# A change to a kernel

A Trainium2 kernel in raw Bass. Each change is traced through the code before it is run; then its result is given, and at the end why.

## The inputs

From the reference program:

~~~python
D_MODEL = 1024
BATCH = 1
SEQ = 512
DEPTH = 1
MEM_LEN = 256
HEAD_DIM = 64
ATTN_WIDTH = D_MODEL // 2
N_Q_HEADS = ATTN_WIDTH // HEAD_DIM
N_KV_HEADS = N_Q_HEADS // 4
Q_PER_KV = N_Q_HEADS // N_KV_HEADS
WINDOW = 128
BLOCK = 128
CONV_CH = D_MODEL // 4
CONV_WIDTH = 31
MEM_WIDTH = D_MODEL // 4
N_MEM_HEADS = MEM_WIDTH // HEAD_DIM
MIX_WIDTH = ATTN_WIDTH + CONV_CH + MEM_WIDTH
ROPE_THETA = 500000.0
ROPE_DIM = HEAD_DIM // 4
D_FF = 256 * math.ceil(8 * D_MODEL / 3 / 256)
EPS = 1e-6
Q_COLS = N_Q_HEADS * HEAD_DIM
KV_COLS = N_KV_HEADS * HEAD_DIM
GLU_COLS = 2 * CONV_CH
MQ_COLS = N_MEM_HEADS * HEAD_DIM
IN_COLS = Q_COLS + 2 * KV_COLS + GLU_COLS + MQ_COLS
SPLITS = [Q_COLS, Q_COLS + KV_COLS, Q_COLS + 2 * KV_COLS, Q_COLS + 2 * KV_COLS + GLU_COLS]
DEPTH_2 = 2
N_MIXERS = 2
N_HEADS = 16
N_KV_HEADS_2 = 4
GROUP = N_HEADS // N_KV_HEADS_2
IDX_HEADS = 8
IDX_DIM = 64
TOPK_MAX = 256
Q_BLOCK = 128
ROPE_THETA_2 = 10000.0
CONV_WIDTH_2 = 3
NORM_EPS = 1e-6
def setup_inputs(seed=0):
    out = dict(first_inputs(seed))
    for name, value in second_inputs(seed + 1).items():
        if name != "x":
            out[name + "_2"] = value
    return out
def setup_inputs(seed=0):
    import zlib
    import numpy as np
    out = dict(_drawn_inputs(seed))
    spreads = {}
    factors = {'g_q': 7.972,
     'g_k': 7.877,
     'sinks': 64.0,
     'b_dw': 3.859,
     'g_conv_ln': 2.918,
     'b_conv_ln': 8.0,
     'g_mem': 8.0,
     'g_mq': 8.0,
     'g_mk': 8.0,
     'norm1_g_2': 4.602,
     'norm2_g_2': 7.299,
     'attn_q_norm_g_2': 8.0,
     'attn_k_norm_g_2': 8.0,
     'idx_k_ln_g_2': 8.0,
     'idx_k_ln_b_2': 8.0}
    for name, (base, spread) in spreads.items():
        noise = np.random.default_rng([zlib.crc32(name.encode()), seed]).standard_normal(out[name].shape)
        drawn = base * np.exp(spread * noise) if base else spread * noise
        out[name] = __import__('jax').numpy.asarray(drawn.astype(out[name].dtype))
    for name, factor in factors.items():
        out[name] = (out[name] * factor).astype(out[name].dtype)
    return out
~~~

## The kernel

This version passes the check below. Parts that the changes do not touch are left out, as marked.

~~~python
import numpy as np
import concourse.bass as bass
from concourse import mybir
F32 = mybir.dt.float32
F32R = mybir.dt.float32r
BF16 = mybir.dt.bfloat16
I32 = mybir.dt.int32
ALU = mybir.AluOpType
ACT = mybir.ActivationFunctionType
AX = mybir.AxisListType
T = 512
NF = 22
NEG = -1.0e30
FLOOR = -3.0e38
KB = 1024
# ... lines 16 to 38 left out
    def matmul(self, out, lhsT, rhs, start, stop):
        n = _free(rhs)
        self.columns = n * lhsT.shape[0] / 128
        return (0.417 if lhsT.dtype == F32R else 1.67) * n + 2
    def transpose(self, out, in_, ident):
        self.columns = 128
        return 54.0
    def activation(self, out, in_, func, bias=0.0, scale=1.0, accum_out=None):
        t = 93 + 0.834 * _free(in_)
        for k in (bias, scale):
            if type(k) is not float:
                t += 93
        return t + (93 if accum_out is not None else 0)
    def tensor_tensor(self, out, in0, in1, op):
        if self.kind == "gp":
            if op == ALU.pow:
                return 630 + 160.0 * _free(in0)
            return 150 + 2.11 * _free(in0)
        return 69 + 1.042 * _free(in0)
    def scalar_tensor_tensor(self, out, in0, scalar, in1, op0, op1):
        return 69 + 1.042 * _free(in0) + (0 if type(scalar) is float else 61)
# ... lines 60 to 85 left out
        self.before = line.last.get(thread)
# ... lines 87 to 98 left out
        self.was, self.board.thread = self.board.thread, self.name
# ... lines 100 to 110 left out
class Line:
# ... lines 112 to 118 left out
    def wait(self, *marks):
        _flat(marks, self.held.setdefault(self.thread(), []))
# ... lines 121 to 128 left out
    def do(self, make, *marks):
        return self.add(make, marks, self.sem, 1)
    def go(self, make, *marks):
        self.add(make, marks, None, 0)
    def dma(self, slot, out, in_, *marks):
        return self.add(lambda e: e.dma_start(out, in_), marks, slot.sem, 16)
    def emit(self, engine):
        seen = {}
        for op in self.order:
# ... lines 138 to 143 left out
            if op.sem is not None:
# ... lines 145 to 155 left out
def arrange(board, slack=100.0):
# ... lines 157 to 185 left out
    while left:
# ... lines 187 to 219 left out
        if op.sem is not None:
# ... lines 221 to 241 left out
def two_blocks(nc, d, out_t, stage=99, dbg=None):
# ... lines 243 to 245 left out
    dv = Line(board, nc.alloc_semaphore("dv"), "dv")
    ac = Line(board, nc.alloc_semaphore("ac"), "ac")
    gp = Line(board, nc.alloc_semaphore("gp"), "gp")
    sp = Line(board, nc.alloc_semaphore("sp"), "sp")
    on = lambda name: Thread(board, name)
    base = (nc.sbuf_base + 63) // 64 * 64
    top = [base]
    def keep(name, shape, dtype):
        n = 4
        for s in shape[1:]:
            n *= s
        at = top[0]
        top[0] += (n + 63) // 64 * 64
        return nc.alloc_sbuf_tensor_at("s_" + name, shape, dtype, offset=at)
    X = keep("x", [128, 8, T], F32)
    n_at = top[0]
    NH = keep("nh", [128, 8, T], F32R)
    NL = keep("nl", [128, 8, T], F32R)
    arena = top[0]
    HH = keep("hh", [128, NF, T], F32R)
    HL = keep("hl", [128, NF, T], F32R)
    NRAW, NSPLIT = 4, 3
    RAW = [keep(f"raw{i}", [128, 1024], F32) for i in range(NRAW)]
    WH = [keep(f"wh{i}", [128, 1024], F32R) for i in range(NSPLIT)]
    WL = [keep(f"wl{i}", [128, 1024], F32R) for i in range(NSPLIT)]
# ... lines 271 to 277 stand in the diff
    MOD = keep("mod", [128, 96], F32)
    ones = keep("ones", [128, 1], F32)
    half = keep("mhalf", [128, 64], F32)
# ... lines 281 to 285 left out
    SS = keep("ss", [128, 80], F32)
    RR = keep("rr", [128, 80], F32)
    small = keep("small", [128, 3, 40], F32)
    newt = keep("newt", [128, 32], F32)
# ... lines 290 to 295 left out
    assert top[0] <= 229344, top[0]
    print('left', 229344 - top[0])
    def vec(name, a=0, n=1):
        s = VEC[name][0] + a
        return V[:, s:s + n]
    ident = C[:, 0:128]
    def at(name, shape, dtype, offset):
        return nc.alloc_sbuf_tensor_at("s_" + name, shape, dtype, offset=offset)
    PS = nc.alloc_psum_tensor("ps", [128, 8, 512], F32)
    free = [[] for _ in range(8)]
    def slot(name):
        return Slot(nc.alloc_semaphore(name))
    m_v = sp.dma(slot("io_v"), V[:, :], d["vec"])
# ... lines 309 to 371 left out
    def prep(number):
        with on("w"):
            split_to(number)
    def split_to(number):
        while len(w_ready) <= number and st["prep"] < len(stream):
# ... lines 377 to 386 left out
            else:
# ... lines 388 to 390 left out
                m1 = ac.do(lambda e, raw=raw, s=s, n=n: e.activation(WH[s][:, 0:n], raw[:, 0:n], ACT.Copy),
                           raw_mark[i], was)
                m2 = lo_on["e"].do(lambda e, raw=raw, s=s, n=n: e.tensor_tensor(
                    WL[s][:, 0:n], raw[:, 0:n], f32r(WH[s][:, 0:n]), ALU.subtract), raw_mark[i], m1, was)
# ... lines 395 to 403 left out
    def mm3(out, a, b, start, stop, mark=False):
        ah, al = a
        bh, bl = b
# ... lines 407 to 412 stand in the diff
    m_ones = dv.do(lambda e: e.memset(ones[:, :], 1.0))
    m_half = dv.do(lambda e: e.memset(half[:, :], -0.5))
# ... lines 415 to 426 left out
    class Norm:
# ... lines 428 to 431 left out
        def add(self, m, mark, src=None):
            src = X[:, m, :] if src is None else src
            if m == 0:
                self.acc = ac.do(lambda e: e.activation(ACC[:, :], src, ACT.Square), mark, *acc_free)
                return
            i, t, was = tt.take()
            sq = ac.do(lambda e: e.activation(t[:, :], src, ACT.Square), mark, was)
# ... lines 439 to 444 left out
        def early(self):
            pe.wait(self.acc, m_ones, free[6])
            for b in range(4):
                pe.go(lambda e, b=b: e.matmul(PS[:, 6, b:b + 1], ACC[:, b * 128:(b + 1) * 128], ones[:, :],
                                              start=b == 0, stop=False))
            self.begun = True
        def finish(self, eps=1e-6, scale=1.0 / 1024):
# ... lines 452 to 463 left out
    acc_free = []
    rc_free = []
    rb_free = []
    rb_reads = []
    def spread(mark):
        pe.wait(mark, m_c, free[7])
# ... lines 470 to 476 left out
        free[7] = [m2]
# ... lines 478 to 485 left out
    n_free = []
    h_free = [[]]
    def project(w, bank, xin, rhs_pair, nk=8, beside=None):
        i, wh, wl, marks = w
        pe.wait(marks, free[bank])
        for k in range(nk):
            pe.wait(xin[k])
# ... lines 493 to 500 left out
    def project2(banks, xin):
        units = [take(NSPLIT - 1), take(NSPLIT - 2)]
        for (i, wh, wl, marks), bank in zip(units, banks):
            pe.wait(marks, free[bank])
        for k in range(8):
            pe.wait(xin[k])
# ... lines 507 to 513 left out
    def ffn(xin, post, rmark_fn, tail, norm, beside={}):
        rmark = None
        hm = []
        was = h_free[0]
# ... lines 518 to 557 left out
        for m in range(8):
            bank = 4 + m % 2
            for a, b in ((0, 8), (8, 15), (15, 22)):
                i, wh, wl, marks = take()
                pe.wait(marks, free[bank])
                for k in range(a, b):
                    pe.wait(hm[k])
# ... lines 565 to 628 left out
    def rope(x, C, S, nf, mark, tables, q=None):
# ... lines 630 to 632 left out
        for k in x.shape[1:]:
            n *= k
        if len(x.shape) == 4:
            form = dict(h=x.shape[2], f=x.shape[3])
            v1 = t1[:, 0:n].rearrange("p (b h f) -> p b h f", **form)
            v2 = t2[:, 0:n].rearrange("p (b h f) -> p b h f", **form)
            f = lambda t: t.unsqueeze(2).to_broadcast([128, x.shape[1], x.shape[2], t.shape[2]])
        else:
            v1 = t1[:, 0:n].rearrange("p (h f) -> p h f", f=x.shape[2])
            v2 = t2[:, 0:n].rearrange("p (h f) -> p h f", f=x.shape[2])
            f = lambda t: t.unsqueeze(1).to_broadcast([128, x.shape[1], t.shape[1]])
        lo, hi = slice(0, nf), slice(nf, 2 * nf)
        a = (q or dv).do(lambda e: e.tensor_tensor(v1, x, f(C), ALU.mult), mark, tables, w1)
        b = dv.do(lambda e: e.tensor_tensor(v2[..., lo], x[..., hi], f(S[..., lo]), ALU.mult), mark, tables, w2)
        c = dv.do(lambda e: e.tensor_tensor(v2[..., hi], x[..., lo], f(S[..., hi]), ALU.mult), mark, tables, w2)
# ... lines 648 to 651 left out
    def rsqrt(y, x, t, *marks, between=lambda: None):
        yi, xi = y.bitcast(I32), x.bitcast(I32)
        a = dv.do(lambda e: e.tensor_scalar(yi, xi, 1, None, ALU.logical_shift_right), *marks)
        a = dv.do(lambda e: e.tensor_scalar(yi, yi, -1.0, float(0x5F3759DF), ALU.mult, ALU.add), a)
        for _ in range(3):
            between()
            a = dv.do(lambda e: e.tensor_tensor(t, y, y, ALU.mult), a)
            between()
            a = dv.do(lambda e: e.scalar_tensor_tensor(t, t, -0.5, x, ALU.mult, ALU.mult), a)
            between()
            a = dv.do(lambda e: e.scalar_tensor_tensor(y, t, 1.5, y, ALU.add, ALU.mult), a)
        return a
    def head_sums(x, ss, n, mark):
        squares, sums = [], []
        for a in range(0, n, 8):
# ... lines 667 to 670 left out
            s = dv.do(lambda e, a=a, k=k, t=t: e.tensor_reduce(
                ss[:, a:a + k], t[:, 0:k * 64].rearrange("p (h f) -> p h f", f=64), AX.X, ALU.add), sq)
            tt.give(i, s)
# ... lines 674 to 689 stand in the diff
            b = dv.do(lambda e: e.tensor_tensor(lo, src, f32r(hi), ALU.subtract), a, was)
        else:
            a = ac.do(lambda e: e.activation(hi, src, ACT.Copy, scale=scale), mark, was)
            b = dv.do(lambda e: e.scalar_tensor_tensor(lo, src, scale, f32r(hi), ALU.mult, ALU.subtract), a, was)
        if bank is not None:
            free[bank] = [b]
        return [a, b]
# ... lines 697 to 710 left out
    def tables1():
        R = ROPE1
        m = angles(0, 8, C[:, 384:392], R[0], R[1])
        m_rope1.extend([m, with_gain(8, R[0], R[1], vec("gq_r", 0, 16), R[2], R[3], m),
                        with_gain(8, R[0], R[1], vec("gk_r", 0, 16), R[4], R[5], m)])
    def tables2():
        R = ROPE2
        m = angles(1, 32, C[:, 392:424], R[0], R[1])
        m_rope2.extend([m, with_gain(32, R[0], R[1], vec("gq2", 0, 64), R[2], R[3], m),
                        with_gain(32, R[0], R[1], vec("gk2", 0, 64), R[4], R[5], m)])
    ffn(list(xin), True, nn.finish, tail1(n2, "g_mix"), n2, {3: tables1, 6: tables2})
    norm = n2
    def finish():
# ... lines 724 to 726 left out
        sp.wait(ends)
# ... lines 728 to 746 left out
    def softmax_rows(P, heads, nk, read, bias, den, rd, marks, extra=None):
        pm = []
        for h in heads:
            pm.append(ac.do(lambda e, h=h: e.activation(P[:, h, nk], read(h)[0], ACT.Exp, bias=bias[:, h:h + 1],
                                                        accum_out=den[:, h:h + 1], **read(h)[1]), marks))
        return pm
    def normalise(P, heads, nk, rd, mark):
        return [gp.do(lambda e, h=h: e.tensor_scalar(P[:, h, nk], P[:, h, nk], rd[:, h:h + 1], 0.0,
# ... lines 755 to 773 left out
                products.pop(0)()
    kraw = at("kraw", [128, 4, 128], F32, arena + 48 * KB)
    qraw = at("qraw", [128, 4, 512], F32, arena + 40 * KB)
# ... lines 777 to 790 stand in the diff
    MVl = at("mvl", [128, 2, 256], F32R, arena + 38 * KB)
    PTh = [at(f"pth{i}", [128, 512], F32R, arena + (40 + 4 * i) * KB) for i in range(4)]
    PTl = [at(f"ptl{i}", [128, 512], F32R, arena + (42 + 4 * i) * KB) for i in range(4)]
    YH = at("yh", [128, 8, T], F32R, arena + 56 * KB)
    YL = at("yl", [128, 8, T], F32R, arena + 72 * KB)
    memh = at("memh", [128, 8, 256], F32R, arena + 56 * KB)
    meml = at("meml", [128, 8, 256], F32R, arena + 72 * KB)
    CACC = at("cacc", [128, 2, T], F32, arena + 64 * KB)
    CACC2 = at("cacc2", [128, T], F32, arena + 68 * KB)
    CTMP = at("ctmp", [128, T], F32, arena + 84 * KB + 512)
    HPAD = at("hpad", [128, 2, 544], F32, arena + 80 * KB)
    PP = [at(f"pp{i}", [128, 8, 256], F32, n_at + 8 * i * KB) for i in range(3)]
    lo_on["e"] = gp
    was = h_free[0]
    xin1 = list(xin)
    blk = lambda b: slice(b * 128, (b + 1) * 128)
# ... lines 807 to 816 left out
    def conv_steps():
        for j, c in taps:
            w = vec("w_dw", c * 31 + j)
            if j == 0:
                conv_m[c] = dv.do(lambda e, c=c, w=w: e.tensor_scalar(
                    CACC[:, c, :], HPAD[:, c, 0:512], w, vec("b_dw", c), ALU.mult, ALU.add), hp[c], pad, was)
# ... lines 823 to 827 left out
    def conv_steps2():
        held = None
        for j in range(NDVE, 31):
            w = vec("w_dw", 31 + j)
# ... lines 832 to 852 left out
        free[gb] = [a]
# ... lines 854 to 857 left out
        free[ab] = [a]
# ... lines 859 to 867 left out
    def mem_steps():
        for m in range(8):
            g = vec("g_mem", m)
            src = memraw[:, m, :]
# ... lines 872 to 883 left out
    def token_major(groups, banks, xpair, xmarks, nblk, cols, per, beside=None, k=0):
        for u in range(groups):
            i, wh, wl, marks = take()
            pe.wait(marks)
            kk = min(per, 8 - k)
            for q in range(kk):
                pe.wait(xmarks[k])
                w = (wh[:, q * cols:(q + 1) * cols], wl[:, q * cols:(q + 1) * cols])
                for b in range(nblk):
                    if k == 0:
                        pe.wait(free[banks[b]])
# ... lines 895 to 916 left out
    with on("k"):
# ... lines 918 to 923 left out
    def mem_norm():
        pe.wait(macc, m_ones, free[6])
# ... lines 926 to 928 left out
        acc_free[:] = [m]
        a = dv.do(lambda e: e.tensor_scalar(SS[:, 64:66], PS[:, 6, 0:2], 1.0 / 1024, 1e-6, ALU.mult, ALU.add), m)
        free[6] = [a]
        m_rmem[:] = [gp.do(lambda e: e.tensor_tensor(RR[:, 64:66], SS[:, 64:66], half[:, 0:2], ALU.pow), a, m_half)]
    with on("mem"):
        mem_norm()
    with on("rmq"):
# ... lines 936 to 938 left out
    n_free[:] = [mq_]
    with on("q"):
        qm = []
        for b in range(4):
            a = ac.do(lambda e, b=b: e.activation(qraw[:, b, :], PS[:, b, :], ACT.Copy, scale=rc[:, b:b + 1]), mq_, was)
# ... lines 944 to 947 left out
    def memb(k, b):
        s = slice(b * 128, (b + 1) * 128)
        return memh[:, k, s], meml[:, k, s]
    with on("q"):
# ... lines 952 to 954 left out
    with on("rq"):
        m_rq = head_inverse(SS[:, 0:32], rq, 32, sums)
# ... lines 957 to 975 stand in the diff
    def mkv_out():
        for b in range(2):
            r = RR[:, 64 + b:65 + b]
            mkm.append(ac.do(lambda e, b=b, r=r: e.activation(mkraw[:, b, :], PS[:, 6 + b, 0:256], ACT.Copy, scale=r),
                             mm_, m_rmem, n_free))
            mvm.append(two_parts(MVh[:, b, :], MVl[:, b, :], PS[:, 6 + b, 256:512], mm_, was, scale=r, bank=6 + b))
    def mk_norm():
        m_rmk = head_rms(mkraw[:, :, :].rearrange("p b n -> p (b n)"), SS[:, 56:64], rmk, 8, mkm)
        m_mk.append(dv.do(lambda e: e.tensor_tensor(mk8, mk8, rmk.unsqueeze(2).to_broadcast([128, 8, 64]),
                                                    ALU.mult), m_rmk))
# ... lines 986 to 993 stand in the diff
    for i in range(3):
        pp.give(i, n_free)
    t_bank = Ring([4, 5])
    o_bank = Ring([6, 7])
    small_free = [[], [], []]
    sinks = vec("sinks", 0, 8)
# ... lines 1000 to 1005 stand in the diff
    s_bank = Ring([0, 1])
    def new_step():
        st_ = Step()
        st_.s, st_.pi, st_.was_p = pp.take()
        st_.P = PP[st_.pi]
        st_.o = st_.s % 3
        st_.small = lambda j, n: small[:, st_.o, 8 * j:8 * j + n]
        st_.ms = {}
        return st_
    def window(n):
        st_ = new_step()
        P = st_.P
        k0 = 0 if n == 0 else (n - 1) * 128
        c0 = 128 if n == 0 else 0
        nk = slice(c0, 256)
        mx, nm, den, rd, sk = (st_.small(j, 8) for j in range(5))
        st_.pm = [None, None]
        def soft(g):
            def f():
                hs = slice(4 * g, 4 * g + 4)
                tops = []
                for i in range(4):
                    e_ = 4 * g + i
                    m = dv.do(lambda e, i=i, e_=e_: e.tensor_tensor_reduce(
                        P[:, e_, nk], PS[:, 2 * g + i // 2, i % 2 * 256 + c0:i % 2 * 256 + 256], C[:, 128 + c0:384],
                        rq[:, n * 8 + 2 * i + g:n * 8 + 2 * i + g + 1], FLOOR, ALU.add, ALU.max, mx[:, e_:e_ + 1]),
                        st_.ms[2 * (i | 1) + g], m_rq8, m_c, st_.was_p, small_free[st_.o])
# ... lines 1033 to 1037 left out
                pm = softmax_rows(P, range(4 * g, 4 * g + 4), nk, lambda h: (P[:, h, nk], {}), nm, den, rd, b)
# ... lines 1039 to 1041 left out
                st_.pm[g] = normalise(P, range(4 * g, 4 * g + 4), nk, rd, c)
                small_free[st_.o] = [small_free[st_.o] if g else None, st_.pm[g][-1]]
            return f
        def score(i):
            def f():
                pe.wait(kT, qT[i])
                for g in range(2):
# ... lines 1049 to 1059 stand in the diff
                if first:
                    st_.ob = o_bank.take()[1]
                bank_t = t_bank.take()[1]
                m = transposes(bank_t, [(P[:, 4 * g + i, c * 128:(c + 1) * 128], i * 128) for i in range(4)], st_.pm[g])
                if g == 1 and last:
                    pp.give(st_.pi, m)
                    p_last.append(m)
                k, kk, pw = pt.take()
                parts = two_parts(PTh[kk][:, :], PTl[kk][:, :], PS[:, bank_t, :], m, pw, bank=bank_t)
                ob = st_.ob
                def product():
                    pe.wait(parts, vm)
                    if first:
                        pe.wait(free[ob])
                    kb = n - 1 + c
                    m = mm3(PS[:, ob, :], (Vh[:, kb, :], Vl[:, kb, :]), (PTh[kk][:, :], PTl[kk][:, :]),
                            first, last, mark=True)
                    pt.give(k, m)
                    if last:
                        rows = slice(64 * g, 64 * g + 64)
                        src = PS[rows, ob, :].rearrange("p (i t) -> p i t", i=4)
                        ym[n].append(two_parts(YH[rows, 0:4, blk(n)], YL[rows, 0:4, blk(n)], src, m, mem_used,
# ... lines 1082 to 1085 left out
        st_.scores = [score(i) for i in range(4)]
        st_.softs = [soft(0), soft(1)]
        st_.turns = [turn(g, c, c == chunks[0], c == chunks[-1]) for g in range(2) for c in chunks]
        return st_
    def memory_step(n):
        st_ = new_step()
# ... lines 1092 to 1094 left out
        nk = slice(0, 256)
        def rest():
# ... lines 1097 to 1099 left out
            a = dv.do(lambda e: e.tensor_reduce(mx, PS[:, b0:b0 + 2, :].rearrange("p a (h k) -> p (a h) k", k=256),
                                                AX.X, ALU.max), list(st_.ms.values()), small_free[st_.o])
            a = dv.do(lambda e: e.scalar_tensor_tensor(pair(nm), pair(mx), -1.0, rgp, ALU.mult, ALU.mult), a, m_rmq8)
            pm = []
            for h in range(4):
                j = h % 2 * 2 + h // 2
                pm.append(ac.do(lambda e, h=h, j=j: e.activation(
                    P[:, h, :], PS[:, b0 + j // 2, j % 2 * 256:j % 2 * 256 + 256], ACT.Exp, bias=nm[:, j:j + 1],
                    scale=r[:, h:h + 1], accum_out=den[:, h:h + 1]), a, st_.was_p))
                free[b0 + j // 2] = [pm[-1]]
            c = dv.do(lambda e: e.reciprocal(rd, den), pm)
            st_.pm = normalise(P, range(4), nk, rd, c)
            small_free[st_.o] = [st_.pm[-1]]
        def score(p):
# ... lines 1114 to 1128 stand in the diff
                if c == 0:
                    st_.ob = o_bank.take()[1]
                    st_.pts = []
                bank_t = t_bank.take()[1]
                m = transposes(bank_t, [(P[:, h, blk(c)], h * 128) for h in range(4)], st_.pm)
                if c == 1:
                    pp.give(st_.pi, m)
                    p_last.append(m)
                k, kk, pw = pt.take()
                parts = two_parts(PTh[kk][:, :], PTl[kk][:, :], PS[:, bank_t, :], m, pw, bank=bank_t)
# ... lines 1139 to 1142 left out
                def product():
                    pe.wait(mvm, free[ob])
                    for p in range(2):
                        for c in range(2):
                            k, kk, parts = pts[c]
                            pe.wait(parts)
                            m = mm3(PS[:, ob, p * 256:p * 256 + 256], (MVh[:, c, blk(p)], MVl[:, c, blk(p)]),
# ... lines 1150 to 1153 left out
                    for g in range(2):
                        rows = slice(64 * g, 64 * g + 64)
                        src = PS[rows, ob, :].rearrange("p (a t) -> p a t", a=2)[:, :, g * 128:g * 128 + 128]
                        ym[4 + n].append(two_parts(YH[rows, 6:8, blk(n)], YL[rows, 6:8, blk(n)], src, m,
# ... lines 1158 to 1160 left out
        st_.scores = [score(0), score(1)]
        st_.softs = [rest]
        st_.turns = [turn(0), turn(1)]
        return st_
    def conv_norm_mean():
        pe.wait(conv_m, m_onesq, free[2])
# ... lines 1167 to 1175 left out
        free[2] = [a]
        return sq
    def conv_norm_var(sq):
        pe.wait(free[2])
# ... lines 1180 to 1187 left out
        free[2] = [a]
        return gp.do(lambda e: e.tensor_tensor(rc[:, :], rv[:, :], half[:, 0:4], ALU.pow), a, rc_free)
    def conv_out(mark):
        pe.wait(mark, m_c, free[3])
# ... lines 1192 to 1204 left out
        free[3] = [a]
# ... lines 1206 to 1209 left out
    def go_through(st_, name):
        for f in st_.scores:
            with on("s" + name):
                f()
        for i, f in enumerate(st_.softs):
            with on(f"x{name}{i}"):
                f()
        for i, f in enumerate(st_.turns):
            g = i * len(st_.softs) // len(st_.turns)
            with on(f"t{name}{g}"):
                f()
            with on(f"p{name}{g}"):
# ... lines 1222 to 1224 left out
    with on("mq"):
# ... lines 1226 to 1231 left out
    with on("mk"):
# ... lines 1233 to 1237 left out
    conv_all.extend(conv_m)
    with on("cn"):
        sq = conv_norm_mean()
        mark = conv_norm_var(sq)
        conv_out(mark)
    for n in range(4):
        go_through(memory_step(n), f"m{n}")
# ... lines 1245 to 1250 stand in the diff
    ymarks.update({k: [ym[4 + n] for n in range(4)] for k in (6, 7)})
    ymarks.update({k: ym_conv for k in (4, 5)})
    def out_projection(A, B, marks, korder, tail, norm):
        for m_ in range(8):
            bank = 4 + m_ % 2
            i, wh, wl, wm = take()
            pe.wait(wm, free[bank])
            for n, k in enumerate(korder):
                if m_ == 7 and n == 7:
                    norm.early()
                pe.wait(marks[k])
                c = k * 128
                mk = mm3(PS[:, bank, :], (wh[:, c:c + 128], wl[:, c:c + 128]), (A[:, k, :], B[:, k, :]),
# ... lines 1264 to 1267 left out
    def tail_add(norm, gname):
        def tail(m, bank, mark):
# ... lines 1270 to 1273 left out
            xin[m] = times_g(m, gname, a, [n_free, p_last])
# ... lines 1275 to 1288 left out
    for l in range(2):
        for k, g in ((1, "n1g"), (4, "n2g")):
            s_ = MOD[:, l * 48 + k * 8:l * 48 + k * 8 + 8]
            m_mod.append(dv.do(lambda e, s_=s_, g=g, l=l: e.scalar_tensor_tensor(
                s_, s_, 1.0, vec(g, l * 8, 8), ALU.add, ALU.mult), m_b))
# ... lines 1294 to 1296 left out
    def modulated(norm, l, half_):
# ... lines 1298 to 1300 left out
        def low(m, i, t, n, h):
            lo = dv.do(lambda e: e.tensor_tensor(NL[:, m, :], t[:, :], f32r(NH[:, m, :]), ALU.subtract),
                       n, h, n_free)
            xin[m] = [h, lo]
            tt.give(i, h, lo)
        for m in range(8):
# ... lines 1307 to 1310 left out
            h = ac.do(lambda e, m=m, t=t, A=A, B=B: e.activation(NH[:, m, :], t[:, :], ACT.Identity,
                                                                 bias=B, scale=A), a, m_mod, n_free)
            n = gp.do(lambda e, t=t, A=A, B=B: e.tensor_scalar(t[:, :], t[:, :], A, B, ALU.mult, ALU.add), a, h, m_mod)
            x_read[m] = [x_read[m], a]
            if late is not None:
# ... lines 1316 to 1318 left out
        free[7] = [a]
    def tail2(norm, l, part, out=False):
        def tail(m, bank, mark):
# ... lines 1322 to 1325 left out
            if norm is not None:
                norm.add(m, a)
                x_read[m] = [norm.acc if m < 7 else norm.last[2]]
        return tail
# ... lines 1330 to 1339 stand in the diff
    MK = at("mk", [128, 1152], BF16, arena + 48 * KB + 4608)
    q2raw = at("q2raw", [128, 2, 4, 512], F32, arena + 56 * KB)
# ... lines 1342 to 1349 stand in the diff
    wiraw = at("wiraw", [128, 4, 8], F32, arena + 86 * KB)
    kih = at("kih", [128, T], F32R, cact_at)
    kil = at("kil", [128, T], F32R, cact_at + 2 * KB)
    OH, OL = NH, NL
    lo_on["e"] = gp
    was = h_free[0]
# ... lines 1356 to 1358 left out
    with on("kk"):
        for b in range(4):
            kim.append(ac.do(lambda e, b=b: e.activation(kiraw[:, b, 0:64], PS[:, 4 + b, 256:320], ACT.Copy),
                             m_kk, was))
            wim.append(ac.do(lambda e, b=b: e.activation(wiraw[:, b, :], PS[:, 4 + b, 320:328], ACT.Copy,
                                                         scale=float(8 ** -0.5 * 64 ** -0.5)), was))
            k2m.append(ac.do(lambda e, b=b: e.activation(k2raw[:, b, :], PS[:, 4 + b, 0:256], ACT.Copy), was))
            free[4 + b] = [k2m[-1]]
    m_qi = token_major(4, (0, 1, 2, 3), nxb, xin, 4, 512, 2)
    with on("ki"):
# ... lines 1369 to 1377 left out
        c = dv.do(lambda e: e.tensor_tensor(ki, ki, full4(s4), ALU.subtract), a)
# ... lines 1379 to 1384 left out
        a = dv.do(lambda e: e.tensor_tensor(ki, ki, over4(vec("ig", 0, 64)), ALU.mult), a, m_v)
        a = dv.do(lambda e: e.tensor_tensor(ki, ki, over4(vec("ib", 0, 64)), ALU.add), a)
        a = rope(kiraw[:, :, 0:64].unsqueeze(2), R[0][:, :, :], R[1][:, :, :], 32, a, m_rope2)
        m_ki = dv.do(lambda e: e.tensor_copy(kiraw[:, :, 64:128], kiraw[:, :, 0:64]), a)
    with on("k2"):
        m_rk2 = head_rms(k2raw[:, :, :].rearrange("p b n -> p (b n)"), SS[:, 0:16], RR[:, 0:16], 16, k2m)
        k16 = k2raw[:, :, :].rearrange("p b (h f) -> p (b h) f", f=64)
        m_k2 = []
        for a_ in range(0, 16, 8):
# ... lines 1394 to 1397 left out
            v4 = k2raw[:, b_:b_ + 2, :].rearrange("p b (h f) -> p b h f", f=64)
            m_k2.append(rope(v4, R[4][:, b_:b_ + 2, :], R[5][:, b_:b_ + 2, :], 32, a, m_rope2))
    qim = []
    for b in range(4):
        with on(f"qi{b}"):
            a = ac.do(lambda e, b=b: e.activation(qiraw[:, b, :], PS[:, b, :], ACT.Copy), m_qi, was)
            free[b] = [a]
            qim.append(rope(qiraw[:, b, :].rearrange("p (h f) -> p h f", f=64), R[0][:, b, :], R[1][:, b, :], 32,
                            a, m_rope2, gp))
    with on("ki"):
# ... lines 1408 to 1427 stand in the diff
    mk_m = {}
    idx_done = []
    it = Ring([at(f"it{i}", [128, T], F32, arena + (40 + 2 * i) * KB) for i in range(4)])
    def index(b):
        nk = (b + 1) * 128
        o = off[b]
# ... lines 1434 to 1444 stand in the diff
                          ms, tw, was)
                free[bank] = [a]
                w = wiraw[:, b, h:h + 1]
                if h == 0:
                    m1 = dv.do(lambda e, t=t, w=w, o=o, nk=nk: e.tensor_scalar(
                        SC[:, o:o + nk - 128], t[:, 0:nk - 128], w, None, ALU.mult), a, wim, was)
                    m2 = dv.do(lambda e, t=t, w=w, o=o, nk=nk: e.scalar_tensor_tensor(
                        SC[:, o + nk - 128:o + nk], t[:, nk - 128:nk], w, C[:, 256:384], ALU.mult, ALU.add), a, m_c)
                    m = [m1, m2]
                else:
                    m = dv.do(lambda e, t=t, w=w, o=o, nk=nk: e.scalar_tensor_tensor(
                        SC[:, o:o + nk], t[:, 0:nk], w, SC[:, o:o + nk], ALU.mult, ALU.add), a, m)
                it.give(i, m)
        i_last.append(ms)
        idx_done.append(m)
        with on(f"top{b}"):
            row = SC[:, o:o + nk]
            e8 = SS[:, 8 * b:8 * b + 8]
            for _ in range(16):
                m = dv.do(lambda e: e.max(e8, row), m, m_k2)
                m = dv.do(lambda e: e.match_replace(row, e8, row, FLOOR), m)
            mk_m[b] = dv.do(lambda e: e.tensor_scalar(MK[:, o:o + nk], row, 0.5 * FLOOR, NEG, ALU.is_gt,
# ... lines 1467 to 1469 left out
    def queries(hf):
# ... lines 1471 to 1473 left out
        for b in range(4):
            with on(f"q{hf}{b}"):
                a = ac.do(lambda e, b=b, hf=hf, banks=banks: e.activation(q2raw[:, hf, b, :], PS[:, banks[b], :],
                                                                          ACT.Copy), mq2, was)
# ... lines 1478 to 1483 left out
        with on(f"q{hf}r"):
# ... lines 1485 to 1494 left out
    n_free[:] = [m_vv]
    v2m = []
# ... lines 1497 to 1502 stand in the diff
        with on(f"qT{c}"):
# ... lines 1504 to 1510 stand in the diff
        pt.give(i, q2_done[i // 2 * 4:i // 2 * 4 + 4])
    pp = Ring([0, 1])
    for i in range(2):
        pp.give(i, ki_done, k2_done, qi_done, idx_done)
# ... lines 1515 to 1528 stand in the diff
        p = g // 2
        s, pi, was_p = pp.take()
        P = P2[pi]
        o = s % 2
        mx, nm, den, rd = (small2[:, o, 4 * j:4 * j + 4] for j in range(4))
        mask = C[:, 256:384] if b == 0 else MK[:, off[b]:off[b] + nk]
        a = []
        for i in range(4):
            col = b * 8 + 2 * i + g % 2
            r = q2r[:, p, col:col + 1]
            m = dv.do(lambda e, i=i, r=r: e.tensor_tensor_reduce(
                P[:, i, 0:nk], PS[:, i, 0:nk], mask, r, FLOOR, ALU.add, ALU.max, mx[:, i:i + 1]),
                ms[i], m_rq2, mk_m.get(b), was_p, small_free[o])
# ... lines 1542 to 1544 left out
        pm = [ac.do(lambda e, i=i: e.activation(P[:, i, 0:nk], P[:, i, 0:nk], ACT.Exp, bias=nm[:, i:i + 1],
                                                accum_out=den[:, i:i + 1]), a) for i in range(4)]
        c = dv.do(lambda e: e.reciprocal(rd, den), pm)
        out = [gp.do(lambda e, i=i: e.tensor_scalar(P[:, i, 0:nk], P[:, i, 0:nk], rd[:, i:i + 1], 0.0,
# ... lines 1549 to 1552 left out
    def values2(b, g, st_):
# ... lines 1554 to 1557 left out
        for c in range(b + 1):
            with on(f"t{b}{g}"):
                tb, bank_t, _ = t_bank.take()
                m = transposes(bank_t, [(P[:, i, blk(c)], i * 128) for i in range(4)], pm)
# ... lines 1562 to 1564 left out
                parts = two_parts(PT2h[kk][:, :], PT2l[kk][:, :], PS[:, bank_t, :], m, pw, bank=bank_t)
            with on(f"p{b}{g}"):
                pe.wait(parts, v2m)
                if c == 0:
                    pe.wait(free[bank_o])
                m = mm3(PS[:, bank_o, :], (v2h[:, c, blk(p)], v2l[:, c, blk(p)]), (PT2h[kk][:, :], PT2l[kk][:, :]),
                        c == 0, c == b, mark=True)
                pt.give(k, m)
        with on(f"p{b}{g}"):
            rows = slice(64 * (g % 2), 64 * (g % 2) + 64)
            src = PS[rows, bank_o, :].rearrange("p (i t) -> p i t", i=4)
            om[b].append(two_parts(OH[rows, 4 * p:4 * p + 4, blk(b)], OL[rows, 4 * p:4 * p + 4, blk(b)], src, m, n_free,
                                   bank=bank_o))
    for b in range(4):
        for g in range(4):
            with on(f"s{b}{g}"):
                ms = scores2(b, g)
# ... lines 1582 to 1587 stand in the diff
    h_free[0] = [m]
    if stage <= 4:
        return finish()
# ... lines 1591 to 1597 left out
    ZH = at("zh", [128, 8, T], F32R, arena)
    ZL = at("zl", [128, 8, T], F32R, arena + 16 * KB)
    ZP = [at(f"zp{i}", [128, 514], F32, arena + (32 + 3 * i) * KB) for i in range(2)]
    was = h_free[0]
# ... lines 1602 to 1604 left out
    for c in range(8):
# ... lines 1606 to 1611 left out
        a = ac.do(lambda e, t=t: e.activation(t[:, :], PS[:, 0, :], ACT.Copy), mc, tw)
        free[0] = [a]
        Z = ZP[c % 2]
        a = dv.do(lambda e, t=t, Z=Z: e.tensor_tensor(Z[:, 2:514], PS[:, 1, :], t[:, :], ALU.mult), a, mu, zfree[c % 2], was)
        free[1] = [a]
        w = [vec("conv_w", c * 3 + j) for j in range(3)]
# ... lines 1618 to 1624 left out
        free[2] = [a]
        zm[c] = two_parts(ZH[:, c, :], ZL[:, c, :], t[:, :], a, was)
# ... lines 1627 to 1644 left out
def layout(inputs, np):
# ... lines 1646 to 1686 left out
    rows = lambda v: np.broadcast_to(v.reshape(1, -1), (128, v.size))
# ... lines 1688 to 1739 left out
~~~

## The check

Each version is built for the chip and then run in the instruction-level simulator with its race detector on. The run must end, and the outputs must be finite and agree with the reference within bounds. A version can fail by a data race, a semaphore race, a deadlock, NaN or inf, wrong values, a read of memory that it has not written, or a refusal by the build. The simulator fills memory that was never written with NaN and refuses most reads of bytes that still belong to an earlier tile. The race detector takes semaphore waits and drains, with what follows from them, as order. Queue order serves between TensorE's matmuls and transposes, except in the row-tile case below; on another engine it does not order a compute instruction's write after an earlier compute instruction's read, whatever the distance. It also counts as data races, when nothing orders them, two engines on one PSUM bank and 32-partition quadrant, reads included; two matmuls from different row tiles of one tiling mode into one bank and quadrant; and two Pool instructions in which different Q7 cores both read or both write the same 16 partitions, the cores being counted from each operand's start partition. A wait on an engine's compute instruction covers its earlier compute instructions. Most reads of SBUF or PSUM bytes last written under another tensor's name are refused, padding included.

## Change 1, to the kernel above

~~~diff
--- before.py
+++ after.py
@@ -271,7 +271,9 @@
     V = keep("vec", [128, NVEC], F32)
     C = keep("cst", [128, NCST], F32)
     tt = Ring([keep(f"t{i}", [128, T], F32) for i in range(4)])
+    acc_at = top[0]
     ACC = keep("acc", [128, T], F32)
+    rb_at = top[0]
     RB = keep("rb", [128, T], F32)
     cact_at = top[0]
     CACT = keep("cact", [128, 1024], F32)
@@ -407,6 +409,12 @@
         pe.go(lambda e: e.matmul(out, ah, bh, start=start, stop=False))
         pe.go(lambda e: e.matmul(out, ah, bl, start=False, stop=False))
         f = lambda e: e.matmul(out, al, bh, start=False, stop=stop)
+        if mark:
+            return pe.do(f)
+        pe.go(f)
+    def mm2(out, s, b, mark=True):
+        pe.go(lambda e: e.matmul(out, s, b[0], start=True, stop=False))
+        f = lambda e: e.matmul(out, s, b[1], start=False, stop=True)
         if mark:
             return pe.do(f)
         pe.go(f)
@@ -674,16 +682,50 @@
             squares.append(sq)
             sums.append(s)
         return squares, sums
+    newt_free = []
     def head_inverse(ss, r, n, sums, between=lambda: None):
         m = dv.do(lambda e: e.tensor_scalar(ss[:, 0:n], ss[:, 0:n], 1.0 / 64, 1e-6, ALU.mult, ALU.add), sums)
-        return rsqrt(r[:, 0:n], ss[:, 0:n], newt[:, 0:n], m, between=between)
+        m = rsqrt(r[:, 0:n], ss[:, 0:n], newt[:, 0:n], m, newt_free, between=between)
+        newt_free[:] = [m]
+        return m
     def head_rms(x, ss, r, n, mark, between=lambda: None):
         return head_inverse(ss, r, n, head_sums(x, ss, n, mark)[1], between)
     def transposes(bank, parts, *marks):
         pe.wait(list(marks), m_c, free[bank])
         for src, col in parts:
-            m = pe.do(lambda e, src=src, col=col: e.transpose(PS[0:src.shape[1], bank, col:col + 128], src, ident))
+            m = pe.do(lambda e, src=src, col=col: e.transpose(PS[:, bank, col:col + 128], src, ident))
         return m
+    ROWS = (slice(0, 64), slice(64, 128))
+    def stacked(S, bank, mark, was=None, scale=None):
+        out = []
+        for g in range(2):
+            r, o = ROWS[g], ROWS[1 - g]
+            k = 1.0 if scale is None else scale[r, :]
+            a = ac.do(lambda e, g=g, r=r, k=k: e.activation(S[g][r], PS[r, bank, :], ACT.Copy, scale=k), mark, was)
+            if scale is None:
+                b = dv.do(lambda e, g=g, r=r, o=o: e.tensor_tensor(S[g][o], PS[r, bank, :], f32r(S[g][r]),
+                                                                   ALU.subtract), a, was)
+            else:
+                b = dv.do(lambda e, g=g, r=r, o=o, k=k: e.scalar_tensor_tensor(
+                    S[g][o], PS[r, bank, :], k, f32r(S[g][r]), ALU.mult, ALU.subtract), a, was)
+            out += [a, b]
+        free[bank] = [b]
+        return out
+    def doubled(H, L, bank, mark, was=None, scale=None):
+        out = []
+        for g in range(2):
+            r = ROWS[g]
+            src = PS[r, bank, :]
+            if len(H[g].shape) == 3:
+                src = src.rearrange("p (a n) -> p a n", a=2)
+            k = 1.0 if scale is None else scale[r, :]
+            a = [ac.do(lambda e, g=g, o=o, k=k, src=src: e.activation(H[g][o], src, ACT.Copy, scale=k), mark, was)
+                 for o in ROWS]
+            b = [dv.do(lambda e, g=g, o=o, k=k, src=src: e.scalar_tensor_tensor(
+                L[g][o], src, k, f32r(H[g][r]), ALU.mult, ALU.subtract), a, was) for o in ROWS]
+            out += a + b
+        free[bank] = [b]
+        return out
     def two_parts(hi, lo, src, mark, was=None, scale=None, bank=None):
         if scale is None:
             a = ac.do(lambda e: e.activation(hi, src, ACT.Copy), mark, was)
@@ -777,14 +819,12 @@
     mqraw = at("mqraw", [128, 4, 256], F32, arena + 50 * KB)
     mkraw = at("mkraw", [128, 2, 256], F32, n_at + 24 * KB)
     memraw = at("memraw", [128, 8, 256], F32, arena)
-    qTh = at("qth", [128, 4, T], F32R, arena)
-    qTl = at("qtl", [128, 4, T], F32R, arena + 8 * KB)
-    kTh = at("kth", [128, T], F32R, arena + 16 * KB)
-    kTl = at("ktl", [128, T], F32R, arena + 18 * KB)
-    mqTh = at("mqth", [128, 2, T], F32R, arena + 20 * KB)
-    mqTl = at("mqtl", [128, 2, T], F32R, arena + 24 * KB)
-    mkTh = at("mkth", [128, 2, 256], F32R, arena + 28 * KB)
-    mkTl = at("mktl", [128, 2, 256], F32R, arena + 30 * KB)
+    qS = at("qs", [128, 8, T], F32R, arena)
+    kH = [at(f"kh{g}", [128, T], F32R, arena + (16 + 2 * g) * KB) for g in range(2)]
+    kL = [at("kl0", [128, T], F32R, rb_at), at("kl1", [128, T], F32R, n_at + 30 * KB)]
+    mqS = at("mqs", [128, 4, T], F32R, arena + 20 * KB)
+    mkH = at("mkh", [128, 4, 256], F32R, arena + 28 * KB)
+    mkL = at("mkl", [128, 4, 256], F32R, n_at + 26 * KB)
     Vh = at("vh", [128, 4, 128], F32R, arena + 32 * KB)
     Vl = at("vl", [128, 4, 128], F32R, arena + 34 * KB)
     MVh = at("mvh", [128, 2, 256], F32R, arena + 36 * KB)
@@ -957,19 +997,19 @@
         m_rq8 = dv.do(lambda e: e.tensor_scalar(rq, rq, 0.125, None, ALU.mult), m_rq)
     with on("k"):
         m = transposes(4, [(kraw[:, b, :], b * 128) for b in range(4)], m_k)
+        kT = doubled(kH, kL, 4, m, [was, rb_free, n_free], scale=vec("gk_n"))
         kT_turn = m
-        kT = two_parts(kTh[:, :], kTl[:, :], PS[:, 4, :], m, was, scale=vec("gk_n"), bank=4)
     qT = []
     qwas = [was, mem_m]
     with on("q"):
         for c in range(4):
             m = transposes(c, [(qraw[:, b, blk(c)], b * 128) for b in range(4)], m_q)
-            qT.append(two_parts(qTh[:, c, :], qTl[:, c, :], PS[:, c, :], m, qwas, scale=vec("gq_n"), bank=c))
+            qT.append(stacked([qS[:, 2 * c, :], qS[:, 2 * c + 1, :]], c, m, qwas, scale=vec("gq_n")))
     raw_done = [m]
     mqT, mkT = [], []
     def mq_turn(p):
         m = transposes(4 + p, [(mqraw[:, b, blk(p)], b * 128) for b in range(4)], mqm)
-        mqT.append(two_parts(mqTh[:, p, :], mqTl[:, p, :], PS[:, 4 + p, :], m, was, scale=vec("gmq"), bank=4 + p))
+        mqT.append(stacked([mqS[:, 2 * p, :], mqS[:, 2 * p + 1, :]], 4 + p, m, was, scale=vec("gmq")))
         raw_done.append(m)
     mkm, mvm = [], []
     m_mk = []
@@ -986,8 +1026,8 @@
     def mk_turn():
         bank = t_bank.take()[1]
         m = transposes(bank, [(mkraw[:, b, blk(p)], p * 256 + b * 128) for p in range(2) for b in range(2)], m_mk)
-        mkT.append(two_parts(mkTh[:, :, :], mkTl[:, :, :], PS[:, bank, :].rearrange("p (a n) -> p a n", a=2), m,
-                             was, scale=vec("gmk"), bank=bank))
+        pick = lambda t: [t[:, g:4:2, :] for g in range(2)]
+        mkT.extend(doubled(pick(mkH), pick(mkL), bank, m, [was, n_free], scale=vec("gmk")))
         p_last.append(m)
     pt = Ring([0, 1, 2, 3])
     pp = Ring([0, 1, 2])
@@ -1000,6 +1040,7 @@
     m_ns = dv.do(lambda e: e.tensor_scalar(nsink[:, :], sinks, -1.0, None, ALU.mult), m_v)
     class Step:
         pass
+    kl_last = [None, None, None]
     ym = [[] for _ in range(8)]
     p_last = []
     mem_used = []
@@ -1049,11 +1090,10 @@
                     bank = 2 * g + i // 2
                     if i % 2 == 0:
                         pe.wait(free[bank])
-                    rows = slice(64 * g, 64 * g + 64)
                     a = i % 2 * 256
-                    st_.ms[2 * i + g] = mm3(
-                        PS[:, bank, a + c0:a + 256], (qTh[rows, i, blk(n)], qTl[rows, i, blk(n)]),
-                        (kTh[rows, k0:(n + 1) * 128], kTl[rows, k0:(n + 1) * 128]), True, True, mark=True)
+                    st_.ms[2 * i + g] = mm2(PS[:, bank, a + c0:a + 256], qS[:, 2 * i + g, blk(n)],
+                                            (kH[g][:, k0:(n + 1) * 128], kL[g][:, k0:(n + 1) * 128]))
+                    kl_last[g] = st_.ms[2 * i + g]
             return f
         def turn(g, c, first, last):
             def f():
@@ -1114,15 +1154,14 @@
             def f():
                 if p == 0:
                     st_.b0 = 2 * (s_bank.take()[1])
-                pe.wait(mqT[p], mkT[0])
+                pe.wait(mqT[p], mkT)
                 for g in range(2):
                     bank = st_.b0 + g
                     if p == 0:
                         pe.wait(free[bank])
-                    rows = slice(64 * g, 64 * g + 64)
-                    st_.ms[2 * p + g] = mm3(
-                        PS[:, bank, p * 256:p * 256 + 256], (mqTh[rows, p, blk(n)], mqTl[rows, p, blk(n)]),
-                        (mkTh[rows, p, :], mkTl[rows, p, :]), True, True, mark=True)
+                    st_.ms[2 * p + g] = mm2(PS[:, bank, p * 256:p * 256 + 256], mqS[:, 2 * p + g, blk(n)],
+                                            (mkH[:, 2 * p + g, :], mkL[:, 2 * p + g, :]))
+                    kl_last[2] = st_.ms[2 * p + g]
             return f
         def turn(c):
             def f():
@@ -1245,6 +1284,8 @@
     if dbg:
         ends = [sp.dma(slot("dbg"), dbg["yh"], f32r(YH[:, :, :]), ym, ym_conv)]
         sp.wait(ends)
+    rb_free[:] = [kl_last[0]]
+    p_last.extend(kl_last[1:])
     norm = Norm()
     korder = (0, 1, 2, 3, 6, 7, 4, 5)
     ymarks = {k: [ym[n] for n in range(4)] for k in range(4)}
@@ -1330,10 +1371,9 @@
     if stage <= 3:
         return finish()
     modulated(norm, 0, 0)
-    q2h = at("q2h", [128, 8, T], F32R, arena)
-    q2l = at("q2l", [128, 8, T], F32R, arena + 16 * KB)
-    k2h = at("k2h", [128, 2, T], F32R, arena + 32 * KB)
-    k2l = at("k2l", [128, 2, T], F32R, arena + 36 * KB)
+    q2S = at("q2s_", [128, 16, T], F32R, arena)
+    k2H = [at(f"k2h{g}", [128, T], F32R, arena + (32 + 2 * g) * KB) for g in range(4)]
+    k2L = [at(f"k2l{g}", [128, T], F32R, o) for g, o in enumerate((cact_at, cact_at + 2 * KB, rb_at, acc_at))]
     v2h = at("v2h", [128, 4, 256], F32R, arena + 40 * KB)
     v2l = at("v2l", [128, 4, 256], F32R, arena + 44 * KB)
     SC = at("sc", [128, 1152], F32, arena + 48 * KB)
@@ -1342,8 +1382,7 @@
     PT2h = [at(f"pt2h{i}", [128, 512], F32R, arena + (56 + 4 * i) * KB) for i in range(4)]
     PT2l = [at(f"pt2l{i}", [128, 512], F32R, arena + (58 + 4 * i) * KB) for i in range(4)]
     P2 = [at(f"pp2{i}", [128, 4, 512], F32, arena + (72 + 8 * i) * KB) for i in range(2)]
-    qih = at("qih", [128, 4, T], F32R, arena)
-    qil = at("qil", [128, 4, T], F32R, arena + 8 * KB)
+    qiS = at("qis", [128, 8, T], F32R, arena)
     qiraw = at("qiraw", [128, 4, 512], F32, arena + 72 * KB)
     k2raw = at("k2raw", [128, 4, 256], F32, arena + 80 * KB)
     kiraw = at("kiraw", [128, 4, 128], F32, arena + 84 * KB)
@@ -1408,20 +1447,13 @@
         m = transposes(0, [(kiraw[:, b, :], b * 128) for b in range(4)], m_ki)
         kiT = two_parts(kih[:, :], kil[:, :], PS[:, 0, :], m, mod_marks, bank=0)
         ki_done = m
-    kT2 = []
-    with on("k2"):
-        for p in range(2):
-            bank = 1 + p
-            m = transposes(bank, [(k2raw[:, b, blk(p)], b * 128) for b in range(4)], m_k2)
-            kT2.append(two_parts(k2h[:, p, :], k2l[:, p, :], PS[:, bank, :], m, was, bank=bank))
-        k2_done = m
     qiT = []
     qi_done = []
     for c in range(4):
         with on(f"qiT{c}"):
             bank = (3, 0, 1, 2)[c]
             m = transposes(bank, [(qiraw[:, b, blk(c)], b * 128) for b in range(4)], qim)
-            qiT.append(two_parts(qih[:, c, :], qil[:, c, :], PS[:, bank, :], m, was, bank=bank))
+            qiT.append(stacked([qiS[:, 2 * c, :], qiS[:, 2 * c + 1, :]], bank, m, was))
             qi_done.append(m)
     off = {1: 0, 2: 256, 3: 640}
     i_last = []
@@ -1434,11 +1466,9 @@
         for h in range(8):
             g = h % 2
             bank = g * 2 + h // 2 % 2
-            rows = slice(64 * g, 64 * g + 64)
             with on(f"is{b}"):
                 pe.wait(qiT[h // 2], kiT, free[bank])
-                ms = mm3(PS[:, bank, 0:nk], (qih[rows, h // 2, blk(b)], qil[rows, h // 2, blk(b)]),
-                         (kih[rows, 0:nk], kil[rows, 0:nk]), True, True, mark=True)
+                ms = mm2(PS[:, bank, 0:nk], qiS[:, h, blk(b)], (kih[:, 0:nk], kil[:, 0:nk]))
             with on(f"iv{b}"):
                 i, t, tw = it.take()
                 a = ac.do(lambda e, t=t, bank=bank, nk=nk: e.activation(t[:, 0:nk], PS[:, bank, 0:nk], ACT.Relu),
@@ -1497,6 +1527,13 @@
     for b in range(4):
         with on(f"v{b}"):
             v2m.append(two_parts(v2h[:, b, :], v2l[:, b, :], PS[:, b, 0:256], m_vv, [was, idx_done], bank=b))
+    kT2 = []
+    with on("k2"):
+        for p in range(2):
+            m = transposes(4 + p, [(k2raw[:, b, blk(p)], b * 128) for b in range(4)], m_k2)
+            kT2.append(doubled(k2H[2 * p:2 * p + 2], k2L[2 * p:2 * p + 2], 4 + p, m,
+                               [was, i_last, rb_free, acc_free]))
+        k2_done = m
     qT2 = []
     q2_done = []
     for c in range(8):
@@ -1504,7 +1541,7 @@
             bank = 4 + c % 4
             m = transposes(bank, [(q2raw[:, c // 4, b, blk(c % 4)], b * 128) for b in range(4)],
                            q2m[4 * (c // 4):4 * (c // 4) + 4])
-            qT2.append(two_parts(q2h[:, c, :], q2l[:, c, :], PS[:, bank, :], m, [was, i_last], bank=bank))
+            qT2.append(stacked([q2S[:, 2 * c, :], q2S[:, 2 * c + 1, :]], bank, m, [was, i_last]))
             q2_done.append(m)
     pt = Ring([0, 1, 2, 3])
     for i in range(4):
@@ -1515,14 +1552,13 @@
     small_free = [[], []]
     def scores2(b, g):
         nk = (b + 1) * 128
-        rows = slice(64 * (g % 2), 64 * (g % 2) + 64)
         p = g // 2
         ms = []
         pe.wait(kT2[p])
         for i in range(4):
             pe.wait(qT2[4 * p + i], free[i])
-            ms.append(mm3(PS[:, i, 0:nk], (q2h[rows, 4 * p + i, blk(b)], q2l[rows, 4 * p + i, blk(b)]),
-                          (k2h[rows, p, 0:nk], k2l[rows, p, 0:nk]), True, True, mark=True))
+            ms.append(mm2(PS[:, i, 0:nk], q2S[:, 8 * p + 2 * i + g % 2, blk(b)],
+                          (k2H[g][:, 0:nk], k2L[g][:, 0:nk])))
         return ms
     def softmax2(b, g, ms):
         nk = (b + 1) * 128
@@ -1582,6 +1618,8 @@
             with on(f"x{b}{g}"):
                 cur = softmax2(b, g, ms)
             values2(b, g, cur)
+    rb_free[:] = ms
+    acc_free[:] = ms
     norm = Norm()
     m = out_projection(OH, OL, {k: [om[b] for b in range(4)] for k in range(8)}, tuple(range(8)), tail2(norm, 0, 2), norm)
     n_free[:] = [m]
~~~

### Trace

1. The diff, hunk by hunk.
 - `acc_at` and `rb_at` record the offsets of ACC and RB (2 KiB each); nothing moves.
 - `mm2` is added: two full-height matmuls, start then stop.
 - `newt_free` orders users of `newt`. `transposes` now writes `PS[:, bank, ...]`. `stacked` and `doubled` are new PSUM evacuations.
 - Block 1 tensors: qS, kH[0..1], kL[0..1] (at RB and at n_at+30K), mqS, mkH, mkL (at n_at+26K).
 - The k, q, mq and mk turns use the new helpers; `kl_last` is added.
 - Window and memory scores use `mm2`. `rb_free` and `p_last` then take the last score marks.
 - Block 2 tensors: q2S, k2H[0..3], k2L[0..3] (CACT, CACT+2K, RB, ACC), qiS. Index scores use `mm2`.
 - The k2 transposes move after v2 and from banks 1,2 to 4,5. q2 goes to `stacked`, scores2 to `mm2`, and `rb_free`, `acc_free` are set at the end.

2. Algebra of `mm2`. For g=0, `S[g][r]` holds q-high on rows 0-63 and `S[g][o]` holds q-low on rows 64-127. `doubled` writes `H[g][o]` for both row halves from `PS[r]`, and likewise L. Therefore S.T@H = qh·kh + ql·kh and S.T@L = qh·kl + ql·kl, four products where the old form had three. For g=1, high is on rows 64-127 and low on 0-63; H and L again repeat head 1 on both halves. The result is at least as accurate.

3. Does the indexer have doubled keys? `kih`, `kil` still come from `two_parts` over all 128 rows. The line `tensor_copy(kiraw[:, :, 64:128], kiraw[:, :, 0:64])` repeats the key before the transpose, so both halves of kih and kil agree. Closed.

4. Indices. Window: chunk i fills qS[2i], qS[2i+1]; the score reads `2 * i + g`. Last trip i=3, g=1 reads slot 7 of 8. Memory: chunk p fills mqS[2p+g]; `t[:, g:4:2, :]` gives mkH slots 0,2 for g=0 and 1,3 for g=1, so a=p lands in slot 2p+g, the slot read. Block 2: chunk c=4p+i fills 2c, 2c+1; the score reads 8p+2i+g%2. For g=3, i=3 that is 8+6+1=15, chunk 7 odd. Keys: p=1 fills k2H[2:4], read as k2H[g] for g=2,3. Index: h reads qiS[h], chunk h//2, half h%2. All agree.

5. Operand legality. `stacked` DVE reads PS[r] and S[g][r], with pointer scale[r, :], and writes S[g][o]. There is one PSUM tensor input, and one SBUF tensor input starting on the scalar's quadrant. Only the output starts elsewhere (0 against 64). The Trainium skill's hang model for VectorE concerns two SBUF tensor inputs in different quadrants; a shifted output only holds the instruction. `doubled` keeps inputs at r too. Legal.

6. PSUM bank conflicts between ScalarE and VectorE. In `stacked`, b0 waits for a0; a1 may run beside b0. a1 reads rows 64-127 and b0 rows 0-63 of the same bank. The PSUM page of the Trainium skill says different quadrants of one bank may be accessed together. In `doubled`, the b list waits on both a's of its half, and the other half's a's are on other quadrants. `free[bank] = [b]` names the last DVE work, which waited for the last ACT work. Closed.

7. Transposes at `PS[:, bank, ...]` need 128-column sources. Printed callers pass kraw[:, b, :] (128), blk slices (128), P chunks of 128 and kiraw[:, b, :] (128). Closed for them.

8. Block 1 placement. qS is 8×2 KiB at 0-16K, kH at 16-20K, mqS 8 KiB at 20-28K, mkH 4 KiB at 28-32K, exactly the old span, with the same `was` and `qwas`. In N: PP ends at 24K, mkraw covers 24-26K, mkL 26-30K, kL1 30-32K, and N ends at 32K. Both new tensors wait for `n_free`, set to [mq_] before the k turn. No overlap.

9. Is the reuse of N by `times_g` ordered after the kL1 and mkL reads? It waits on `[n_free, p_last]`, and p_last gains kl_last[1:]. Memory steps alternate bank pairs, so could m2's scores follow m3's? The output projection waits on ymarks from every memory step and window before a tail can write, so every score is upstream. Closed.

10. kL0 at RB. `doubled(kH, kL, 4, m, [was, rb_free, n_free], ...)` must follow all RB readers. How `rb_free` and `rb_reads` are filled, and whether the convolution's GLU and conv_out lines touch RB, is left out. The printed call waits on the list named for this purpose. The later RB writer is given kl_last[0], and its norm follows the output projection. No printed line breaks the order; this stays a residual risk.

11. Block 2 keys. k2L[0], k2L[1] overlay kih, kil exactly; the wait on `i_last` covers the index matmuls, last of each b. k2L[2] and k2L[3] wait on rb_free and acc_free. Earlier modulation feeds NH/NL, whose projections give k2raw, so its upstream reads precede the transposes. k2H sits at 32-40K, before v2h at 40K. q2S 0-32K waits for `i_last`, covering qiS. Closed.

12. The move of the k2 turn. k2raw at 80-84K must live until then. q2raw is 56-72K, qiraw 72-80K, SC and MK lie below 56K, and kiraw begins at 84K. P2[1] at 80K waits through `pp.give(i, ki_done, k2_done, ...)`, still after `k2_done = m`. Banks 4,5 are taken through free[4], free[5], and qT2 c=0,1 then wait on the doubled marks. Can a cycle form? Every mark refers to an earlier-built instruction, and index work does not depend on k2H. No cycle.

13. End of block 2. `rb_free[:] = ms`, `acc_free[:] = ms` with ms from scores2(3,3). Its waits on free[i] chain it behind earlier softmax reads of earlier scores. Norm.add takes `*acc_free` at m == 0. Closed.

14. `newt_free`: the first op of a new `rsqrt` waits for the last op of the former; the list is updated after. This only adds backward edges. Score banks hold two halves; start=True clears bits, not data, and each half is complete before the next starts. Closed.

15. Weighing. No fault is found in printed lines. The riskiest new access is kL0 written over RB; the closing line is `[was, rb_free, n_free]`, resting on how rb_free is kept. If it were incomplete the failure would be a data race. The forecast is a pass.

Verdict before the run: it passes the check (chance of passing: 77 in 100).

### Result

The version passed the check.

## Why change 1 passed

A near version failed with a data race:

~~~text
PsumBankConflict: PSUM bank conflict (core 0): DVE READ(ps) and the earlier Activation READ(ps) both use PSUM bank 4, partitions 0-31, and nothing orders them: the earlier instruction is Activation instruction #222 and engine DVE is only synchronized with Activation instructions through #217.
Prior Instruction I-16262 : ACT Activation out=[dt.float32r@s_kh0_107_set+32768:[[512, 64], [1, 512]]] in=[dt.float32@ps_set+2048:[[4096, 64], [1, 512]], 0, dt.float32@s_vec_64_set+253:[[552, 64], [1, 1]], 0] func=ActivationFunctionType.Copy  update:S[ac]++1
[cut]
~~~

From that version to this one:

~~~diff
--- before.py
+++ after.py
@@ -683,7 +683,10 @@
             sums.append(s)
         return squares, sums
+    newt_free = []
     def head_inverse(ss, r, n, sums, between=lambda: None):
         m = dv.do(lambda e: e.tensor_scalar(ss[:, 0:n], ss[:, 0:n], 1.0 / 64, 1e-6, ALU.mult, ALU.add), sums)
-        return rsqrt(r[:, 0:n], ss[:, 0:n], newt[:, 0:n], m, between=between)
+        m = rsqrt(r[:, 0:n], ss[:, 0:n], newt[:, 0:n], m, newt_free, between=between)
+        newt_free[:] = [m]
+        return m
     def head_rms(x, ss, r, n, mark, between=lambda: None):
         return head_inverse(ss, r, n, head_sums(x, ss, n, mark)[1], between)
@@ -717,9 +720,9 @@
                 src = src.rearrange("p (a n) -> p a n", a=2)
             k = 1.0 if scale is None else scale[r, :]
-            for o in ROWS:
-                a = ac.do(lambda e, g=g, o=o, k=k, src=src: e.activation(H[g][o], src, ACT.Copy, scale=k), mark, was)
-                b = dv.do(lambda e, g=g, o=o, k=k, src=src: e.scalar_tensor_tensor(
-                    L[g][o], src, k, f32r(H[g][o]), ALU.mult, ALU.subtract), a, was)
-                out += [a, b]
+            a = [ac.do(lambda e, g=g, o=o, k=k, src=src: e.activation(H[g][o], src, ACT.Copy, scale=k), mark, was)
+                 for o in ROWS]
+            b = [dv.do(lambda e, g=g, o=o, k=k, src=src: e.scalar_tensor_tensor(
+                L[g][o], src, k, f32r(H[g][r]), ALU.mult, ALU.subtract), a, was) for o in ROWS]
+            out += a + b
         free[bank] = [b]
         return out
~~~

The place most easily broken is `doubled`. It reads each half of one PSUM bank twice on ScalarE and twice on VectorE, since both row halves of `H[g]` and `L[g]` come from the same `PS[r, bank, :]`.

The near version looped `for o in ROWS`, and each `b` waited only for its own `a`. The copy for the second `o` could therefore read the bank while the first `b` read it. The message fits. I-16262 reads 64 partitions of bank 4 from partition 0 (`ps_set+2048`) and writes `s_kh0` at +32768, which is 64 × 512, so row 64: g=0, second `o`. The printed part of the message does not show the DVE reader, but the code leaves only the first `b` of g=0: the second `b` waits for this copy, and the g=1 ones read rows 64-127. DVE was synchronized only through #217, not #222.

Here `a` is a list over `ROWS`, and every `b` takes that whole list. The g=1 copies may overlap g=0's `b`, but in other quadrants. The deciding rule is the check's bank and quadrant rule, shown by the message. The PSUM page of the Trainium skill measures ScalarE-read against VectorE-read as a collision, and different quadrants as clean.

`f32r(H[g][r])` also starts on the quadrant of the pointer scalar `k`.

The trace in hindsight. The forecast was right. Step 6 decided it: "the b list waits on both a's of its half", with the other half in other quadrants, is exactly what the near version lacked. Step 5 adds that inputs stay at `r`. Step 15 ranked kL0 over RB as riskiest, while the near run broke in the bank reads of step 6. Step 10 rested on left-out RB users, and step 13's claim that `free[i]` chains behind softmax reads rests on left-out lines as well. The pass settles both doubts for the simulator's check only. Step 14 treated `newt_free` as harmless extra order; the near message says nothing about it.

To carry over. When one PSUM region is evacuated several times by ScalarE and VectorE, check every cross-engine pair of reads on each bank and quadrant, not only each producer with its own consumer. A later copy can meet an earlier subtract.
